# A change to a kernel

A Trainium2 kernel in raw Bass. Each change is traced through the code before it is run; then its result is given, and at the end why.

## The inputs

From the reference program:

~~~python
D_MODEL = 1024
BATCH = 1
SEQ = 512
DEPTH = 2
GRID_W = 64
CTX_LEN = 256
EPS = 1e-6
N_MOD = 6
F32 = jnp.float32
SSD_HEADS = 8
SSD_HEAD_DIM = 64
SSD_INNER = SSD_HEADS * SSD_HEAD_DIM
SSD_GROUPS = 2
SSD_STATE = 64
SSD_CONV_W = 3
SSD_CHUNK = 128
SSD_CONV_DIM = SSD_INNER + 2 * SSD_GROUPS * SSD_STATE
DIFF_HEADS = 4
DIFF_QK_DIM = 32
DIFF_V_DIM = 2 * DIFF_QK_DIM
DIFF_INNER = DIFF_HEADS * DIFF_V_DIM
MLA_HEADS = 4
MLA_Q_LORA = 192
MLA_KV_LORA = 128
MLA_NOPE = 64
MLA_ROPE = 32
MLA_V = 64
MLA_INNER = MLA_HEADS * MLA_V
MIX_WIDTH = SSD_INNER + DIFF_INNER + MLA_INNER
SSD_COLS = 2 * SSD_INNER + 2 * SSD_GROUPS * SSD_STATE + 2 * SSD_HEADS
DIFF_COLS = 3 * DIFF_HEADS * DIFF_V_DIM
MLA_COLS = MLA_Q_LORA + MLA_KV_LORA + MLA_ROPE
IN_COLS = SSD_COLS + DIFF_COLS + MLA_COLS
N_EXPERTS = 16
EC_CAPACITY = 2
EXPERT_FF = 1024
ROPE_BASE = 10000.0
Q_BLOCK = 128
kernel_name = 'hybrid_ssd_diffattn_mla_ecmoe_dit'
~~~

The reference program's inputs, by name, type and shape:

~~~text
x: float32 [1, 512, 1024]
c: float32 [1, 1024]
ctx: float32 [1, 256, 1024]
c_ctx: float32 [1024]
ada_w: float32 [2, 1024, 6144]
ada_b: float32 [2, 6144]
norm_mix_pre: float32 [2, 1024]
norm_mix_post: float32 [2, 1024]
norm_ffn_pre: float32 [2, 1024]
norm_ffn_post: float32 [2, 1024]
w_in: float32 [2, 1024, 2416]
ssd_conv_w: float32 [2, 3, 768]
ssd_conv_b: float32 [2, 768]
ssd_a_log: float32 [2, 2, 8]
ssd_dt_bias: float32 [2, 2, 8]
ssd_d: float32 [2, 8]
ssd_norm: float32 [2, 512]
diff_lam_q1: float32 [2, 32]
diff_lam_k1: float32 [2, 32]
diff_lam_q2: float32 [2, 32]
diff_lam_k2: float32 [2, 32]
diff_subln: float32 [2, 64]
mla_q_norm: float32 [2, 192]
mla_w_q_up: float32 [2, 192, 384]
mla_kv_norm: float32 [2, 128]
mla_w_kv_up: float32 [2, 128, 512]
w_out: float32 [2, 1024, 1024]
router_w: float32 [2, 1024, 16]
router_b: float32 [2, 16]
w_gate: float32 [2, 16, 1024, 1024]
w_up: float32 [2, 16, 1024, 1024]
w_down: float32 [2, 16, 1024, 1024]
~~~

## The kernel

This version passes the check below. Parts that the changes do not touch are left out, as marked.

~~~python
import math
from contextlib import ExitStack
import numpy as np
import concourse.bass as bass
from concourse import mybir
ALU = mybir.AluOpType
ACT = mybir.ActivationFunctionType
F32 = mybir.dt.float32
U32 = mybir.dt.uint32
AX_X = mybir.AxisListType.X
P = 128
D = 1024
KD = D // P
DEPTH = 2
CTX, SEQ, GRID_W = 256, 512, 64
TOK = CTX + SEQ
NT = TOK // P
CT = CTX // P
# ... lines 19 to 22 left out
CONV_T = (SI + 2 * SG * SN) // P
DH, DQ, DV = 4, 32, 64
MH, MQL, MKL, MN, MR, MV = 4, 192, 128, 64, 32, 64
MQK = MN + MR
# ... lines 27 to 32 left out
NE, FF = 16, 1024
CAP_L, CAP_C = 2 * SEQ // NE, 2 * CTX // NE
BLK = 512
# ... lines 36 to 40 left out
K_ID, K_TRU, K_TRL, K_ROT, K_ONE = (i * P for i in range(5))
K_COS = 5 * P
K_SIN = K_COS + SEQ
K_EPS = K_SIN + SEQ
K_MAP = K_EPS + 1
K_TWO = K_MAP + 4
K_SEG = K_TWO + 2
K_GRP = K_SEG + 7
K_ROW = K_GRP + SG
K_END = K_ROW + 3
R_ADAB, R_MPRE, R_FPRE, R_MPOST, R_FPOST = 0, 48, 56, 64, 72
R_CW, R_CB, R_QN, R_KVN, R_SN, R_SUB, R_C = 80, 98, 104, 106, 107, 111, 112
B_ALOG, B_DTB, B_DSK, B_RB, B_LAM, B_END = 0, 16, 32, 40, 56, 184
# ... lines 54 to 82 left out
    for i, base in enumerate((CTX, CTX + SEQ // 2)):
# ... lines 84 to 89 left out
def query_tiles(l):
    return list(range(NT)) if l < DEPTH - 1 else list(range(CT, NT))
def spans(t):
    return ((0, CTX),) if t < CT else ((0, 512), (512, TOK))
def stored(l):
    return sum(len(query_tiles(i)) for i in range(l + 1))
# ... lines 96 to 101 left out
def job_plan():
    at, n = {}, 0
    for l in range(DEPTH):
        q = len(query_tiles(l))
        for name, c in [("par", 1), ("ada0", 4), ("h", NT),
                        ("qk", 4), ("rot", 4), ("v", 2), ("datt", 4 * DH * q),
                        ("mla", 3), ("ada1", 4), ("mlaT", 3), ("mq", MH), ("mrot", MH + 1), ("mk", MH), ("mv", 2),
                        ("matt", 3 * MH * q),
                        ("ada2", 4), ("xbc", CONV_T), ("cum", 1), ("acT", 2), ("z0", 1), ("xT", NT),
                        ("gm", 2), ("rb", 1), ("tail", 3 * q), ("lg", 1), ("aT", 1), ("idx", 1),
                        ("gf", 2)]:
            at[l, name] = n
            n += c
    return at
def att_job(base, maps, n, u, kind, m=0):
    def start(i):
        return base + maps + i * (maps + 1) + max(0, i - 1)
    if kind == "score":
        return base + m if u == 0 else start(u - 1) + m
# ... lines 121 to 126 stand in the diff
        order += [("mix", c + 1)] * (c + 1 < n) + [("out", c)] + [("turn", c - 2)] * (c >= 2)
# ... lines 128 to 157 left out
def expert_turns(b):
# ... lines 159 to 164 stand in the diff
    def tile(self, j):
        return self.ps[j % NSLOT]
    def fill(self, j):
        return self.s_full[j % NSLOT], 1
    def free(self, j):
        return self.s_free[j % NSLOT], 1
    def filled(self, j, turn=0):
        return self.s_full[j % NSLOT], turn + (j // NSLOT + 1)
    def freed(self, j, turn=0):
        return self.s_free[j % NSLOT], turn + (j // NSLOT + 1)
    def empty(self, j, turn=0):
        return (self.s_free[j % NSLOT], turn + j // NSLOT) if j >= NSLOT else self.first
class Tally:
    def __init__(self):
        self.n = {}
    def next(self, sem, k=1):
        self.n[sem.name] = self.n.get(sem.name, 0) + k
        return sem, self.n[sem.name]
# ... lines 183 to 189 stand in the diff
        def sem(name):
            return ctx.enter_context(nc.semaphore(name))
        ring = [sb(f"ring{i}", KD * BLK) for i in range(RING)]
        X = sb("resid", NT * D)
        K = sb("const", K_END)
        wqu = sb("w_q_up", DEPTH * 2 * MH * MQK)
        wkv = sb("w_kv_up", DEPTH * MH * (MN + MV))
        wrt = sb("w_router", DEPTH * KD * NE)
        pack = sb("pack", DEPTH * P)
        par = sb("par", DEPTH * P)
        rowp = sb("rowp", DEPTH * B_END)
        sc = sb("silu_c", KD * 32)
        mrow = [sb(f"mod_rows{i}", BLK) for i in range(2)]
        mraw = sb("mod_raw", 96)
# ... lines 204 to 207 left out
        dummy = sb("mark", 8)
        ssum, rstd = sb("ssum", 64), sb("rstd", 64)
# ... lines 210 to 213 left out
        A = sb("arena", arena_cols)
        ps = [ctx.enter_context(nc.psum_tensor(f"ps{i}", [P, 1024], F32)) for i in range(NSLOT)]
        ring_full = [sem(f"ring_full{i}") for i in range(RING)]
        half_used = sem("half_used")
        s_load, s_x, s_late = sem("first_loads"), sem("residual_loads"), sem("late_loads")
        s_out, s_zero, s_dtw = sem("out_stored"), sem("pack_zeroed"), sem("dt_columns")
        s_xst, x_back = sem("residual_stored"), [sem(f"residual_back{t}") for t in range(NT)]
        J = Slots(ps, [sem(f"ps_full{i}") for i in range(NSLOT)], [sem(f"ps_free{i}") for i in range(NSLOT)],
                  (s_load, 16 * N_FIRST))
        dve_step, act_step = sem("dve_step"), sem("act_step")
        dve_ph, act_ph, pool_ph = sem("dve_phase"), sem("act_phase"), sem("pool_phase")
        S = {n: sem(n) for n in [
            "silu_ready", "mod_rows", "xn_ready", "h_ready", "lam_dots", "lam_exps", "qk_roped", "q_split",
            "negmax", "prob_ready", "o_ss", "o_rstd", "lat_ss", "lat_rstd", "lat_scaled", "kr_ready", "kr_all",
# ... lines 228 to 234 stand in the diff
            "gu_ctx", "gu_lat", "hid_turned", "hid_ctx_turned", "rows_turned", "down_lat", "down_ctx", "blocks_used",
            "silu_ctx", "silu_lat", "hid_ctx", "hid_lat", "hidT_lat", "hidT_ctx", "rows_mod", "y_lat", "y_ctx"]}
        extra_full = [sem(f"extra_full{i}") for i in range(EXTRA)]
        s_fzero, s_hst = sem("sum_rows_zeroed"), sem("rows_stored")
# ... lines 239 to 241 left out
        def kc(c, n=P):
            return K[:, c:c + n]
        ident, ones, eps = kc(K_ID), kc(K_ONE), K[:, K_EPS:K_EPS + 1]
        def Xt(t):
            return X[:, t * D:(t + 1) * D]
# ... lines 247 to 249 left out
        def view(ap, **kw):
            (k, n), = kw.items()
            return ap.rearrange(f"p ({k} n) -> p {k} n", **{k: n})
        def spread(ap, n, axis, shape):
            return ap.unsqueeze(axis).to_broadcast(shape)
        hT = view(ar(0, KD * TOK), k=KD)
# ... lines 256 to 258 left out
        xn = [ar(a1 + i * D, D) for i in range(2)]
        junk = ar(a1 + 2 * D, D)
# ... lines 261 to 268 left out
        QT, KT = view(ar(a1, MH * TOK), h=MH), view(ar(a1 + MH * TOK, MH * TOK), h=MH)
# ... lines 270 to 280 left out
        XC = 640 + SG
        XB = view(xr(0, CONV_T * TOK), m=CONV_T)
# ... lines 283 to 290 left out
        SB, BC = view(ar(a6, 1024), h=SH), ar(a6 + 1024, TOK)
# ... lines 292 to 306 left out
        Fa = view(ar(NT * D, NT * D), t=NT)
# ... lines 308 to 314 left out
        slots, rows, nearer_ = ar(16352, 6 * 48), ar(16640, 3 * NE), ar(16688, NE)
        GBf = [ar(b1 + i * D, D) for i in range(2)]
        diagf = [view(ar(b1 + (2 + i) * D, D), k=KD) for i in range(2)]
        sq_f = ar(b1 + 4 * D, D)
        par_l = [par[:, l * P:(l + 1) * P] for l in range(DEPTH)]
        row_l = [rowp[:, l * B_END:(l + 1) * B_END] for l in range(DEPTH)]
        mod3 = mod[:, :].rearrange("p (m s) -> p m s", s=2)
        cA, cF, cGm, cGf = (coef[:, 16 * i:16 * i + 16].rearrange("p (k s) -> p k s", s=2) for i in range(4))
# ... lines 323 to 326 left out
        sum_hbm = [nc.dram_tensor(f"expert_sums{l}", (TOK, D), F32).ap() for l in range(DEPTH)]
        x_hbm = nc.dram_tensor("residual", (TOK, D), F32).ap()
# ... lines 329 to 340 left out
        zero = A[:, arena_cols - 256:arena_cols]
        row_no, row_gate = small[:, 0:32].bitcast(U32), small[:, 32:64]
        BLOCKS, LET_GO = expert_blocks()
        def expert_block(l, n):
            b, turn = n % XRING, n // XRING + 1
            if b < RING:
                return ring[b], ring_full[b], 16 * (block_base(l) // RING + PRE_BLOCKS // RING + turn)
            return extra[b - RING], extra_full[b - RING], 16 * (l * expert_turns(b) + turn)
# ... lines 349 to 361 stand in the diff
                    return
                if 7 <= b < 15:
                    sp.wait_ge(half_used, l * 12 + b - 2)
# ... lines 365 to 369 left out
                name, k = {4: ("qk", 3), 5: ("v", 1), 6: ("mla", 2), 15: ("xbc", 3),
# ... lines 371 to 410 stand in the diff
                srcs = [aw[:, :, b * BLK:(b + 1) * BLK] for b in range(4)]
                srcs += [wi[:, :, c:c + n] for c, n in ((COL_QK, 512), (COL_V, 256), (COL_MLA, MLA_COLS))]
                srcs += [aw[:, :, b * BLK:(b + 1) * BLK] for b in range(4, 12)]
# ... lines 414 to 440 stand in the diff
                        sp.wait_ge(*let_go(l - 1, [n for n in range(6 * NE) if n % XRING == b][-1]))
                    sp.dma_start(ringv(jl + b)[:, :, 0:src.shape[2]], src).then_inc(ring_full[(jl + b) % RING], 16)
# ... lines 443 to 462 left out
        def _(pool):
# ... lines 464 to 468 left out
            def phase():
                pool.memset(dummy[0:1, 0:1], 0.0).then_inc(pool_ph, 1)
                for s in (pool_ph, dve_ph, act_ph):
                    pool.wait_ge(*g.next(s))
# ... lines 473 to 480 left out
            def add_rows(l, e):
# ... lines 482 to 491 left out
                if ctx_on:
# ... lines 493 to 500 stand in the diff
                    pool.tensor_copy(KT[MN:MQK, h, :], KT[MN:MQK, 0, :]).then_inc(S["kr_all"], 1)
# ... lines 502 to 532 left out
                    src = x_hbm[tiles, :] if l else (T["ctx"][0, tiles, :] if t < CT
                                                     else T["x"][0, (t - CT) * P:(t - CT + 1) * P, :])
# ... lines 535 to 550 left out
                if l + 1 < DEPTH:
                    for i, t in enumerate(q):
# ... lines 553 to 562 stand in the diff
                for s in (act_ph, dve_ph, pool_ph):
                    act.wait_ge(*a.next(s))
            def log_exp_table():
                act.preload_act_table_set("natural_log_exp_and_others")
            def rsqrt(dst, src, n_feat, signal):
                act.activation(dst, src, ACT.Ln, bias=eps, scale=1.0 / n_feat).then_inc(act_step, 1)
                act.wait_ge(*a.next(act_step))
                act.activation(dst, dst, ACT.Exp, scale=-0.5).then_inc(signal, 1)
# ... lines 571 to 573 left out
            def square(t, junk_):
                act.activation(junk_, Xt(t), ACT.Square, accum_out=ssum[:, 56 + t:57 + t]).then_inc(act_step, 1)
                act.wait_ge(*a.next(act_step))
            def latent_norms():
                act.wait_ge(*a.next(S["lat_ss"]))
                act.activation(rstd[:, 0:NT], ssum[:, 0:NT], ACT.Ln, bias=eps, scale=1.0 / MQL)
                act.activation(rstd[:, 8:8 + NT], ssum[:, 8:8 + NT], ACT.Ln, bias=eps, scale=1.0 / MKL).then_inc(act_step, 1)
# ... lines 581 to 606 stand in the diff
                act.wait_ge(*a.next(act_step))
                act.activation(rstd[:, r], rstd[:, r], ACT.Exp, scale=-0.5).then_inc(act_step, 1)
# ... lines 609 to 628 stand in the diff
# ... lines 629 to 648 left out
            for l in range(DEPTH):
                def jb(n):
                    return JOB[l, n]
                rw, pc, q = row_l[l], par_l[l], query_tiles(l)
# ... lines 653 to 671 stand in the diff
# ... lines 672 to 674 left out
                    copy_out(QK[:, m, c:TOK], J.tile(jb("qk") + m)[:, c:TOK], jb("qk") + m, scale=DQ ** -0.5 if m < 2 else 1.0)
                def split_queries(h):
                    for m in range(2):
                        i = 2 * (h % 2) + m
                        act.activation(QS[:, i, tq:TOK], QK[:, h // 2, tq:TOK], ACT.Copy,
                                       scale=K[:, K_MAP + i:K_MAP + i + 1]).then_inc(S["q_split"], 1)
# ... lines 681 to 821 left out
                def normed(i):
                    act.wait_ge(*a.next(S["x_ready"]))
                    square(q[i], rn)
                    residual_rstd(q[i], q[i] + 1)
                    norm_tile(htok[:, q[i], :], q[i])
# ... lines 827 to 882 left out
                for t in q:
# ... lines 884 to 901 stand in the diff
            dve.wait_ge(s_load, 16 * N_FIRST)
            TT = dve.tensor_tensor
            def phase():
# ... lines 905 to 916 stand in the diff
# ... lines 917 to 938 left out
            def parameters(l):
# ... lines 940 to 944 left out
                for i in range(2):
                    dve.tensor_scalar(fac[:, 4 + i:5 + i], pc[:, R_SUB:R_SUB + 1], 1.0 - LINIT[l], None, ALU.mult)
# ... lines 947 to 953 stand in the diff
                dve.wait_ge(*v.next(dve_step))
            def coefficients(l, which):
                for dst, m0, col, one in which:
                    ins = dve.scalar_tensor_tensor(dst, mod3[:, m0:m0 + 8, :], one,
                                                   par_l[l][:, col:col + 8].unsqueeze(2).to_broadcast([P, KD, 2]),
                                                   ALU.add, ALU.mult)
# ... lines 960 to 967 stand in the diff
                rw, pc, q = row_l[l], par_l[l], query_tiles(l)
                nq, t0 = len(q), q[0]
# ... lines 970 to 980 stand in the diff
# ... lines 981 to 1033 left out
                R = slice(MN, MQK)
# ... lines 1035 to 1052 left out
                def mla_finish(u, h, t, j):
                    dve.tensor_scalar(matt[:, t, 256 + h * MV:256 + (h + 1) * MV], J.tile(j)[:, 0:MV],
                                      rcol[:, 2 * (u % 2):2 * (u % 2) + 1], None, ALU.mult).then_inc(*J.free(j))
# ... lines 1056 to 1062 stand in the diff
                dve.scalar_tensor_tensor(dts[1], dts[0], -1.0, dts[0], ALU.mult, ALU.min).then_inc(S["dt_neg"], 1)
                dve.wait_ge(*v.next(S["dt_exp"]))
                dve.tensor_scalar(dts[2], dts[1], 1.0, None, ALU.add).then_inc(S["dt_w"], 1)
# ... lines 1066 to 1086 left out
                dve.tensor_scalar(dts[1], DTV, 1e-30, None, ALU.max).then_inc(S["dt_floor"], 1)
                dve.wait_ge(*v.next(S["dt_log"]))
                dve.tensor_scalar(dts[1], dts[1], -1.0, None, ALU.mult).then_inc(S["log_ready"], 1)
# ... lines 1090 to 1123 left out
                for t in q:
                    ins = TT(view(Y[:, t, :], h=SH), view(XT[:, t, 0:SI], h=SH),
# ... lines 1126 to 1132 stand in the diff
                def nearer(i):
# ... lines 1134 to 1180 left out
                        dve.tensor_copy(HS[d], ps[3][:, 768:1024]).then_inc(S["rec_out"], 1)
# ... lines 1182 to 1351 left out
                if l + 1 < DEPTH:
                    dve.wait_ge(s_late, 16 * N_LATE)
# ... lines 1354 to 1369 stand in the diff
            pe.wait_ge(s_load, 16 * N_FIRST)
            mm = pe.matmul
            def phase(n):
                for s in (dve_ph, act_ph, pool_ph):
                    pe.wait_ge(*w_.next(s, n))
# ... lines 1375 to 1386 stand in the diff
            def token_major(j, w, tiles, n, stride):
                pe.wait_ge(*J.empty(j))
# ... lines 1389 to 1394 left out
            def turn_tile(j, src, n=KD):
                pe.wait_ge(*J.empty(j))
                o = J.tile(j)
                for k in range(n):
                    ins = pe.transpose(o[:, k * P:(k + 1) * P], src(k), ident)
                ins.then_inc(*J.fill(j))
            def attention(l, heads, base, maps, score, P_of, PT_of, v_of):
# ... lines 1402 to 1424 left out
                for u in range(n):
# ... lines 1426 to 1429 left out
                              n_keys(units[u][1]) // P)
# ... lines 1431 to 1455 stand in the diff
                o = J.tile(j)
                for hf in range(2):
# ... lines 1458 to 1469 stand in the diff
                wb, q = block_base(l), query_tiles(l)
# ... lines 1471 to 1489 stand in the diff
                    pe.wait_ge(*J.empty(j))
# ... lines 1491 to 1534 left out
                R = slice(MN, MQK)
# ... lines 1536 to 1700 left out
                pe.wait_ge(S["rec_out"], r0 + 2 * NT)
# ... lines 1702 to 1708 stand in the diff
                pe.wait_ge(*J.empty(j))
                for k in range(KD):
                    mm(J.tile(j)[0:NE, 0:2], wr[:, k, :], mod3[:, 24 + k, :], start=k == 0, stop=False)
                mm(J.tile(j)[0:NE, 0:2], row_l[l][0:1, B_RB:B_RB + NE], ones[0:1, 0:2], start=False, stop=True)\
# ... lines 1713 to 1882 left out
                phase(1)
# ... lines 1884 to 1890 stand in the diff
          'mla_kv_norm', 'mla_w_kv_up', 'w_out', 'router_w', 'router_b', 'w_gate', 'w_up', 'w_down']
def kernel(**inputs):
# ... lines 1893 to 1895 left out
    arrays, T = {}, {}
# ... lines 1897 to 1900 left out
        T[name] = nc.dram_tensor("in_" + name, arrays["in_" + name].shape, F32, kind="ExternalInput").ap()
# ... lines 1902 to 1905 left out
~~~

## The check

Each version is built for the chip and then run in the instruction-level simulator with its race detector on. The run must end, and the outputs must be finite and agree with the reference within bounds. A version can fail by a data race, a semaphore race, a deadlock, NaN or inf, wrong values, a read of memory that it has not written, or a refusal by the build. The simulator fills memory that was never written with NaN and refuses most reads of bytes that still belong to an earlier tile.

## Change 1, to the kernel above

~~~diff
--- before.py
+++ after.py
@@ -121,6 +121,10 @@
     if kind == "turn":
         return start(u) + (maps if u + 1 < n else 0)
     return base + n * (maps + 2) - 1 if u == n - 1 else att_job(base, maps, n, u + 1, "turn") + 1
+def ada_job(l, part, b):
+    return JOBS[l, f"ada{part}"] + b + (NT if l == 0 and part == 0 and b >= 2 else 0)
+def turn_job(t):
+    return JOBS[0, "h"] - 2 + t
 def tail_job(base, n, kind, i):
     order = [("mix", 0)]
     for c in range(n):
@@ -159,6 +163,7 @@
     return len([n for n in range(6 * NE) if n % XRING == b])
 def block_base(l):
     return l * RING * (PRE_BLOCKS // RING + expert_turns(0))
+JOBS = job_plan()
 class Slots:
     def __init__(self, ps, s_full, s_free, first):
         self.ps, self.s_full, self.s_free, self.first = ps, s_full, s_free, first
@@ -183,7 +188,7 @@
 N_PACK, N_ROWS, N_UPS = 17, 8, 4
 N_FIRST, N_LATE = 1 + N_PACK + N_ROWS, N_UPS + (DEPTH - 1) * (N_PACK + N_ROWS + N_UPS)
 def build(nc, T, out):
-    JOB = job_plan()
+    JOB = JOBS
     with ExitStack() as ctx:
         def sb(name, cols, dt=F32):
             return ctx.enter_context(nc.sbuf_tensor(name, [P, cols], dt))
@@ -228,7 +233,7 @@
             "q_roped", "conv_mid", "xbc_ready", "dt_exp", "dt_w", "dt_ln", "neg_a", "la_ready",
             "dt_neg", "turned_cums", "spread_cums", "decayed",
             "cb_full", "cb_out", "seg_full_f", "seg_full_b", "seg_out_f", "seg_out_b", "z_full", "z_out", "z_ready",
-            "y_full", "y_out", "rec_full", "rec_out", "gated", "dt_floor", "dt_log", "log_ready", "cb_dots", "x_ready", "coef_ready", "ac_ready",
+            "y_full", "y_out", "rec_full", "rec_out", "gated", "dt_floor", "dt_log", "log_ready", "cb_dots", "x_ready", "coef_ready", "x_rstd", "ac_ready",
             "dec_exp", "w_ready", "mask_ready", "xw_ready", "g_rstd", "diag_ready", "m_rstd",
             "router_exp", "aff_ready", "topk_ready", "ft_ready", "routed", "wr_scaled", "top_found", "gates_spread",
             "out_ready",
@@ -349,13 +354,46 @@
         def let_go(l, n):
             name, k = LET_GO[n]
             return S[name], l * LET_GO_COUNT[name] + k
+        def small_loads(load, l, pack_to=None, rows_to=None, ups_to=None):
+            pk = pack[:, l * P:(l + 1) * P]
+            def rows(at, src, n):
+                load(pk[at:at + n, :], src.rearrange("(r c) -> r c", c=P), pack_to)
+            if pack_to is not None:
+                rows(R_C, T["c"][0], KD)
+                rows(R_C + KD, T["c_ctx"], KD)
+                rows(R_ADAB, T["ada_b"][l], 48)
+                for at, nm in ((R_MPRE, "norm_mix_pre"), (R_FPRE, "norm_ffn_pre"), (R_MPOST, "norm_mix_post"),
+                               (R_FPOST, "norm_ffn_post")):
+                    rows(at, T[nm][l], KD)
+                for w in range(3):
+                    rows(R_CW + CONV_T * w, T["ssd_conv_w"][l, w], CONV_T)
+                rows(R_CB, T["ssd_conv_b"][l], CONV_T)
+                rows(R_QN, T["mla_q_norm"][l, 0:P], 1)
+                load(pk[R_QN + 1:R_QN + 2, 0:MQL - P], T["mla_q_norm"][l:l + 1, P:MQL], pack_to)
+                rows(R_KVN, T["mla_kv_norm"][l], 1)
+                rows(R_SN, T["ssd_norm"][l], 4)
+                for i in range(2):
+                    load(pk[R_SUB:R_SUB + 1, i * DV:(i + 1) * DV], T["diff_subln"][l:l + 1, :], pack_to)
+            if rows_to is not None:
+                for at, n, nm in ((B_ALOG, 16, "ssd_a_log"), (B_DTB, 16, "ssd_dt_bias"), (B_DSK, 8, "ssd_d"),
+                                  (B_RB, 16, "router_b"), (B_LAM, 32, "diff_lam_q1"), (B_LAM + 32, 32, "diff_lam_k1"),
+                                  (B_LAM + 64, 32, "diff_lam_q2"), (B_LAM + 96, 32, "diff_lam_k2")):
+                    src = T[nm][l]
+                    if n == 16 and nm != "router_b":
+                        src = src.rearrange("a b -> (a b)")
+                    load(row_l[l][:, at:at + n], src.partition_broadcast(P), rows_to)
+            if ups_to is not None:
+                wq = wqu[:, l * 2 * MH * MQK:(l + 1) * 2 * MH * MQK]
+                load(wq[:, 0:MH * MQK], T["mla_w_q_up"][l, 0:P, :], ups_to)
+                load(wq[0:MQL - P, MH * MQK:2 * MH * MQK], T["mla_w_q_up"][l, P:MQL, :], ups_to)
+                load(wkv[:, l * 512:(l + 1) * 512], T["mla_w_kv_up"][l], ups_to)
+                load(view(wrt[:, l * KD * NE:(l + 1) * KD * NE], k=KD),
+                     T["router_w"][l].rearrange("(k p) n -> p k n", p=P), ups_to)
         block = ctx.enter_context(nc.Block())
         @block.sync
         def _(sp):
-            count = {}
             def load(dst, src, signal):
                 sp.dma_start(dst, src).then_inc(signal, 16)
-                count[signal.name] = count.get(signal.name, 0) + 1
             def block_used(l, b):
                 if b < 4:
                     sp.wait_ge(half_used, l * 12 + b + 1)
@@ -371,40 +409,6 @@
                            16: ("xbc", 5), 18: ("tail", 0), 19: ("tail", 0)}[b]
                 j = tail_job(JOB[l, "tail"], n, "out", n - 1) if b >= 18 else JOB[l, name] + k
                 sp.wait_ge(*J.filled(j))
-            def small_loads(l, rows_to, ups_to):
-                pk = pack[:, l * P:(l + 1) * P]
-                def rows(at, src, n):
-                    load(pk[at:at + n, :], src.rearrange("(r c) -> r c", c=P), rows_to)
-                if rows_to is not None:
-                    rows(R_C, T["c"][0], KD)
-                    rows(R_C + KD, T["c_ctx"], KD)
-                    rows(R_ADAB, T["ada_b"][l], 48)
-                    for at, nm in ((R_MPRE, "norm_mix_pre"), (R_FPRE, "norm_ffn_pre"), (R_MPOST, "norm_mix_post"),
-                                   (R_FPOST, "norm_ffn_post")):
-                        rows(at, T[nm][l], KD)
-                    for w in range(3):
-                        rows(R_CW + CONV_T * w, T["ssd_conv_w"][l, w], CONV_T)
-                    rows(R_CB, T["ssd_conv_b"][l], CONV_T)
-                    rows(R_QN, T["mla_q_norm"][l, 0:P], 1)
-                    load(pk[R_QN + 1:R_QN + 2, 0:MQL - P], T["mla_q_norm"][l:l + 1, P:MQL], rows_to)
-                    rows(R_KVN, T["mla_kv_norm"][l], 1)
-                    rows(R_SN, T["ssd_norm"][l], 4)
-                    for i in range(2):
-                        load(pk[R_SUB:R_SUB + 1, i * DV:(i + 1) * DV], T["diff_subln"][l:l + 1, :], rows_to)
-                    for at, n, nm in ((B_ALOG, 16, "ssd_a_log"), (B_DTB, 16, "ssd_dt_bias"), (B_DSK, 8, "ssd_d"),
-                                      (B_RB, 16, "router_b"), (B_LAM, 32, "diff_lam_q1"), (B_LAM + 32, 32, "diff_lam_k1"),
-                                      (B_LAM + 64, 32, "diff_lam_q2"), (B_LAM + 96, 32, "diff_lam_k2")):
-                        src = T[nm][l]
-                        if n == 16 and nm != "router_b":
-                            src = src.rearrange("a b -> (a b)")
-                        load(row_l[l][:, at:at + n], src.partition_broadcast(P), rows_to)
-                if ups_to is not None:
-                    wq = wqu[:, l * 2 * MH * MQK:(l + 1) * 2 * MH * MQK]
-                    load(wq[:, 0:MH * MQK], T["mla_w_q_up"][l, 0:P, :], ups_to)
-                    load(wq[0:MQL - P, MH * MQK:2 * MH * MQK], T["mla_w_q_up"][l, P:MQL, :], ups_to)
-                    load(wkv[:, l * 512:(l + 1) * 512], T["mla_w_kv_up"][l], ups_to)
-                    load(view(wrt[:, l * KD * NE:(l + 1) * KD * NE], k=KD),
-                         T["router_w"][l].rearrange("(k p) n -> p k n", p=P), ups_to)
             for l in range(DEPTH):
                 jl = block_base(l)
                 aw, wi, wo = (T[n][l].rearrange("(k p) n -> p k n", p=P) for n in ("ada_w", "w_in", "w_out"))
@@ -414,27 +418,12 @@
                 srcs += [wi[:, :, c:c + n] for c, n in ((COL_X, 512), (COL_B, 256), (COL_Z, 512))]
                 srcs += [wo[:, :, b * BLK:(b + 1) * BLK] for b in range(2)]
                 for b, src in enumerate(srcs):
-                    if l == 0:
-                        if b == 0:
-                            load(K[:, :], T["const"], s_load)
-                        if b == 1:
-                            sp.wait_ge(s_zero, 2)
-                            small_loads(0, s_load, None)
-                            assert count[s_load.name] == N_FIRST
-                        if b == 2:
-                            for t in range(NT):
-                                load(Xt(t), T["ctx"][0, t * P:(t + 1) * P, :] if t < CT
-                                     else T["x"][0, (t - CT) * P:(t - CT + 1) * P, :], s_x)
-                        if b == 4:
-                            small_loads(0, None, s_late)
-                            sp.wait_ge(s_zero, 4)
-                            for l1 in range(DEPTH):
-                                for t in query_tiles(l1):
-                                    sp.dma_start(sum_hbm[l1][t * P:(t + 1) * P, :].rearrange("p (a n) -> p a n", n=256),
-                                                 zero.unsqueeze(1).to_broadcast([P, 4, 256])).then_inc(s_fzero, 16)
-                            for l1 in range(1, DEPTH):
-                                small_loads(l1, s_late, s_late)
-                            assert count[s_late.name] == N_LATE
+                    if l == 0 and b == 0:
+                        load(K[:, :], T["const"], s_load)
+                        for t in range(NT):
+                            load(Xt(t), T["ctx"][0, t * P:(t + 1) * P, :] if t < CT
+                                 else T["x"][0, (t - CT) * P:(t - CT + 1) * P, :], s_x)
+                        small_loads(load, 0, rows_to=s_load)
                     if b >= RING:
                         block_used(l, b - RING)
                     elif l:
@@ -493,8 +482,19 @@
                     pool.wait_ge(S["y_ctx"], l * NE + e + 1)
                     pool.indirect_dma_start(quarters_sum[l], at_rows(e, NE), y_c[e % 2], None, compute_op=ALU.add)\
                         .then_inc(put_ctx, 16)
+            def load(dst, src, signal):
+                pool.dma_start(dst, src).then_inc(signal, 16)
             for l in range(DEPTH):
                 phase()
+                if l == 0:
+                    small_loads(load, 0, ups_to=s_late)
+                    for l1 in range(1, DEPTH):
+                        small_loads(load, l1, s_late, s_late, s_late)
+                    pool.wait_ge(s_zero, 4)
+                    for l1 in range(DEPTH):
+                        for t in query_tiles(l1):
+                            pool.dma_start(sum_hbm[l1][t * P:(t + 1) * P, :].rearrange("p (a n) -> p a n", n=256),
+                                           zero.unsqueeze(1).to_broadcast([P, 4, 256])).then_inc(s_fzero, 16)
                 phase()
                 pool.wait_ge(*g.next(S["kr_ready"]))
                 for h in range(1, MH):
@@ -553,10 +553,11 @@
                         if t in query_tiles(l + 1):
                             pool.wait_ge(S["x_ready"], nq + i + 1)
                             pool.dma_start(x_hbm[t * P:(t + 1) * P, :], Xt(t)).then_inc(s_xst, 16)
-                phase()
         @block.scalar
         def _(act):
             a = Tally()
+            act.wait_ge(s_zero, 2)
+            small_loads(lambda dst, src, signal: act.dma_start(dst, src).then_inc(signal, 16), 0, pack_to=s_load)
             act.wait_ge(s_load, 16 * N_FIRST)
             def phase():
                 act.activation(dummy[0:1, 1:2], K[0:1, 0:1], ACT.Copy).then_inc(act_ph, 1)
@@ -581,26 +582,23 @@
                 act.wait_ge(*a.next(act_step))
                 act.activation(rstd[:, 0:NT], rstd[:, 0:NT], ACT.Exp, scale=-0.5)
                 act.activation(rstd[:, 8:8 + NT], rstd[:, 8:8 + NT], ACT.Exp, scale=-0.5).then_inc(S["lat_rstd"], 1)
+            def rows_out(l, part, b):
+                act.wait_ge(half_used, l * 12 + 4 * part + b + 1)
+                if 4 * part + b >= 2:
+                    act.wait_ge(*J.filled(ada_job(l, part, b - 2) if b >= 2 else ada_job(l, part - 1, b + 2)))
+                act.activation(mrow[b % 2][:, :], J.tile(ada_job(l, part, b))[:, 0:BLK], ACT.Copy).then_inc(S["mod_rows"], 1)
+            def columns_out(l, part, b):
+                j, c = ada_job(l, part, b), 8 * (4 * part + b)
+                act.wait_ge(*J.filled(j))
+                act.activation(mraw[:, c:c + 8], J.tile(j)[:, BLK:BLK + 8], ACT.Copy).then_inc(*J.free(j))
             def modulation(l, part):
                 for b in range(5):
-                    j = JOB[l, f"ada{part}"] + b
-                    if l == 0 and part == 0 and b == 2:
-                        act.wait_ge(s_x, 16 * NT)
-                        for t in range(NT):
-                            square(t, junk)
                     if part == 1 and b == 1:
                         latent_norms()
                     if b < 4:
-                        n = l * 12 + 4 * part + b + 1
-                        act.wait_ge(half_used, n)
-                        if 4 * part + b >= 2:
-                            before = JOB[l, f"ada{part}"] + b - 2 if b >= 2 else JOB[l, f"ada{part - 1}"] + b + 2
-                            act.wait_ge(*J.filled(before))
-                        act.activation(mrow[b % 2][:, :], J.tile(j)[:, 0:BLK], ACT.Copy).then_inc(S["mod_rows"], 1)
+                        rows_out(l, part, b)
                     if b >= 1:
-                        act.wait_ge(*J.filled(j - 1))
-                        c = 8 * (4 * part + b - 1)
-                        act.activation(mraw[:, c:c + 8], J.tile(j - 1)[:, BLK:BLK + 8], ACT.Copy).then_inc(*J.free(j - 1))
+                        columns_out(l, part, b - 1)
             def residual_rstd(t0, t1):
                 r = slice(56 + t0, 56 + t1)
                 act.activation(rstd[:, r], ssum[:, r], ACT.Ln, bias=eps, scale=1.0 / D).then_inc(act_step, 1)
@@ -609,20 +607,38 @@
                 act.wait_ge(*a.next(act_step))
             def norm_tile(dst, t):
                 act.activation(dst, Xt(t), ACT.Copy, scale=rstd[:, 56 + t:57 + t]).then_inc(S["xn_ready"], 1)
-            def modulate(dst, j, c_scale, c_shift, s):
-                act.wait_ge(*J.filled(j))
-                for k in range(KD):
-                    ins = act.activation(dst[:, k, :], J.tile(j)[:, k * P:(k + 1) * P], ACT.Identity,
-                                         bias=c_shift[:, k, s:s + 1], scale=c_scale[:, k, s:s + 1])
-                ins.then_inc(*J.free(j))
-            def conditioning(l):
-                act.wait_ge(*J.freed(JOB[l, "par"]))
+            def modulate(dst, src, k, s):
+                return act.activation(dst, src, ACT.Identity, bias=mod3[:, k, s:s + 1], scale=cA[:, k, s:s + 1])
+            def first_rows():
+                act.wait_ge(*J.freed(JOB[0, "par"]))
                 act.wait_ge(s_zero, 1)
                 act.activation(view(sc[:, :], k=KD)[:, :, 0:2],
-                               par_l[l][:, R_C:R_C + 16].rearrange("p (s k) -> p k s", s=2), ACT.Silu)\
+                               par_l[0][:, R_C:R_C + 16].rearrange("p (s k) -> p k s", s=2), ACT.Silu)\
                     .then_inc(S["silu_ready"], 1)
                 log_exp_table()
-                modulation(l, 0)
+                act.wait_ge(s_x, 16 * NT)
+                for t in range(NT):
+                    square(t, sq_f)
+                residual_rstd(0, NT)
+                rows_out(0, 0, 0)
+                norm_tile(Fa[:, 0, :], 0)
+                rows_out(0, 0, 1)
+                columns_out(0, 0, 0)
+                norm_tile(Fa[:, 1, :], 1)
+                columns_out(0, 0, 1)
+                for t in range(2, NT):
+                    norm_tile(Fa[:, t, :], t)
+                rows_out(0, 0, 2)
+                rows_out(0, 0, 3)
+                columns_out(0, 0, 2)
+                columns_out(0, 0, 3)
+                for t in range(NT):
+                    act.wait_ge(*J.freed(turn_job(t)))
+                act.wait_ge(S["coef_ready"], 1)
+                for k in range(KD // 2, KD):
+                    for s, c0, c1 in ((1, 0, CTX), (0, CTX, TOK)):
+                        ins = modulate(hT[:, k, c0:c1], hT[:, k, c0:c1], k, s)
+                ins.then_inc(S["h_ready"], 1)
             def softmax(l, heads, base, maps, P_of, PT_of, after_exps=None):
                 units = [(h, t) for h in range(heads) for t in query_tiles(l)]
                 n = len(units)
@@ -653,19 +669,19 @@
                 nq = len(q)
                 ctx_on = l < DEPTH - 1
                 if l == 0:
-                    conditioning(0)
-                def h_tile(t):
-                    if l == 0 and t == 1:
-                        act.wait_ge(S["coef_ready"], 1)
-                    modulate(hT[:, :, t * P:(t + 1) * P], jb("h") + t, cA, mod3[:, 0:8, :], 1 if t < CT else 0)
-                residual_rstd(0, NT)
-                for t in range(NT):
-                    if t >= 2:
-                        act.wait_ge(*J.filled(jb("h") + t - 2))
-                    norm_tile(xn[t % 2], t)
-                    if t % 2 == 0 and t:
-                        h_tile(t - 1)
-                h_tile(NT - 1)
+                    first_rows()
+                else:
+                    act.wait_ge(S["coef_ready"], l + 1)
+                    for b in (0, 2, 4):
+                        j = jb("h") + b
+                        act.wait_ge(*J.filled(j))
+                        for i in range(4 if b == 0 else 2):
+                            if b == 0:
+                                ins = modulate(hT[:, i, 0:CTX], J.tile(j)[:, i * CTX:(i + 1) * CTX], i, 1)
+                            else:
+                                ins = modulate(hT[:, 2 * b - 4 + i, CTX:TOK], J.tile(j)[:, i * SEQ:(i + 1) * SEQ],
+                                               2 * b - 4 + i, 0)
+                        ins.then_inc(*J.free(j))
                 phase()
                 act.wait_ge(*a.next(S["lam_dots"]))
                 act.activation(lam[:, 132:134], lam[:, 128:130], ACT.Exp).then_inc(S["lam_exps"], 1)
@@ -884,18 +900,26 @@
                     act.dma_start(Fa[:, t, :], sum_hbm[l][t * P:(t + 1) * P, :]).then_inc(sum_loaded[t], 16)
                 for s in range(2):
                     copy_out(GBf[s], J.tile(jb("gf") + s)[:, :], jb("gf") + s)
-                if ctx_on:
-                    conditioning(l + 1)
-                for t in q:
+                def summed(t):
                     act.wait_ge(sum_loaded[t], 16 * (l + 1 if t >= CT else 1))
                     act.activation(sq_f, Fa[:, t, :], ACT.Square, accum_out=ssum[:, t:t + 1]).then_inc(act_step, 1)
                     act.wait_ge(*a.next(act_step))
-                rsqrt(rstd[:, q[0]:NT], ssum[:, q[0]:NT], D, S["m_rstd"])
+                    rsqrt(rstd[:, t:t + 1], ssum[:, t:t + 1], D, S["m_rstd"])
+                def residual(t):
+                    act.wait_ge(*a.next(S["x_ready"]))
+                    square(t, sq_f)
+                    rsqrt(rstd[:, 56 + t:57 + t], ssum[:, 56 + t:57 + t], D, S["x_rstd"])
+                for i, t in enumerate(q):
+                    summed(t)
+                    if ctx_on:
+                        if i < 4:
+                            rows_out(l + 1, 0, i)
+                        if 1 <= i <= 4:
+                            columns_out(l + 1, 0, i - 1)
+                        if i:
+                            residual(q[i - 1])
                 if ctx_on:
-                    for t in q:
-                        act.wait_ge(*a.next(S["x_ready"]))
-                        square(t, sq_f)
-                phase()
+                    residual(q[-1])
         @block.vector
         def _(dve):
             v = Tally()
@@ -905,12 +929,8 @@
                 dve.memset(dummy[0:1, 4:5], 0.0).then_inc(dve_ph, 1)
                 for s in (dve_ph, act_ph, pool_ph):
                     dve.wait_ge(*v.next(s))
-            def modulate(dst, j, c_scale, c_shift, s):
-                dve.wait_ge(*J.filled(j))
-                TT(dst, view(J.tile(j)[:, :], k=KD), c_scale[:, :, s].unsqueeze(2).to_broadcast([P, KD, P]),
-                   ALU.mult).then_inc(*J.free(j))
-                dve.wait_ge(*J.freed(j))
-                return TT(dst, dst, c_shift[:, :, s].unsqueeze(2).to_broadcast([P, KD, P]), ALU.add)
+            def modulate(dst, src, k, s):
+                return dve.tensor_scalar(dst, src, cA[:, k, s:s + 1], mod3[:, k, s:s + 1], ALU.mult, ALU.add)
             def attend(l, base, maps, heads, weigh, finish):
                 units = [(h, t) for h in range(heads) for t in query_tiles(l)]
                 n = len(units)
@@ -947,7 +967,7 @@
                 dve.memset(fac[:, 6:8], 1.0)
             def add_bias(l, part, b0, b1):
                 for b in range(4):
-                    dve.wait_ge(*J.freed(JOB[l, part] + b))
+                    dve.wait_ge(*J.freed(ada_job(l, part, b)))
                 TT(mod3[:, 4 * b0:4 * b1, :], mraw[:, 8 * b0:8 * b1].rearrange("p (m s) -> p m s", s=2),
                    par_l[l][:, R_ADAB + 4 * b0:R_ADAB + 4 * b1].unsqueeze(2).to_broadcast([P, 4 * (b1 - b0), 2]),
                    ALU.add).then_inc(dve_step, 1)
@@ -960,8 +980,9 @@
                 ins.then_inc(dve_step, 1)
                 dve.wait_ge(*v.next(dve_step))
             def first_modulation(l):
-                add_bias(l, "ada0", 0, 4)
+                add_bias(l, 0, 0, 4)
                 coefficients(l, ((cA, 8, R_MPRE, 1.0),))
+                dve.memset(dummy[0:1, 5:6], 0.0).then_inc(S["coef_ready"], 1)
             for l in range(DEPTH):
                 def jb(n):
                     return JOB[l, n]
@@ -970,11 +991,17 @@
                 ctx_on = l < DEPTH - 1
                 if l == 0:
                     parameters(0)
+                    for t in range(NT):
+                        dve.wait_ge(*J.filled(turn_job(t)))
+                        dve.tensor_copy(hT[:, :, t * P:(t + 1) * P], view(J.tile(turn_job(t))[:, :], k=KD))\
+                            .then_inc(*J.free(turn_job(t)))
                     first_modulation(0)
-                    dve.memset(dummy[0:1, 5:6], 0.0).then_inc(S["coef_ready"], 1)
-                for t in range(0, NT, 2):
-                    modulate(hT[:, :, t * P:(t + 1) * P], jb("h") + t, cA, mod3[:, 0:8, :],
-                             1 if t < CT else 0).then_inc(S["h_ready"], 1)
+                    for t in range(NT):
+                        dve.wait_ge(*J.freed(turn_job(t)))
+                    for k in range(KD // 2):
+                        for s, c0, c1 in ((1, 0, CTX), (0, CTX, TOK)):
+                            ins = modulate(hT[:, k, c0:c1], hT[:, k, c0:c1], k, s)
+                    ins.then_inc(S["h_ready"], 1)
                 phase()
                 for i in range(2):
                     c = B_LAM + 64 * i
@@ -1056,7 +1083,7 @@
                 attend(l, jb("matt"), 1, MH, mla_weigh, mla_finish)
                 phase()
                 if l == 0:
-                    dve.wait_ge(s_fzero, 16 * NT)
+                    dve.wait_ge(s_fzero, 16 * stored(DEPTH - 1))
                 TT(view(dts[0], t=NT), view(DTV, t=NT),
                    rw[:, B_DTB:B_DTB + 16].unsqueeze(1).to_broadcast([P, NT, 16]), ALU.add).then_inc(dve_step, 1)
                 dve.wait_ge(*v.next(dve_step))
@@ -1126,7 +1153,7 @@
                              db[:, t, :].unsqueeze(2).to_broadcast([P, SH, SP]), ALU.mult)
                 ins.then_inc(dve_step, 1)
                 dve.wait_ge(*v.next(dve_step))
-                add_bias(l, "ada2", 4, 12)
+                add_bias(l, 2, 4, 12)
                 coefficients(l, ((cGm, 16, R_MPOST, 0.0), (cF, 32, R_FPRE, 1.0), (cGf, 40, R_FPOST, 0.0)))
                 c0, r0 = stored(l) - nq, 2 * NT * l
                 gates = gate_order(q)
@@ -1354,16 +1381,34 @@
                     parameters(l + 1)
                 for s in range(2):
                     dve.wait_ge(*J.freed(jb("gf") + s))
-                dve.wait_ge(*v.next(S["m_rstd"]))
-                for t in q:
+                def normed(t):
+                    dve.wait_ge(*v.next(S["x_rstd"]))
+                    dve.tensor_scalar(Fa[:, t, :], Xt(t), rstd[:, 56 + t:57 + t], None, ALU.mult).then_inc(S["xn_ready"], 1)
+                def turned_out(b):
+                    j = JOB[l + 1, "h"] + b
+                    dve.wait_ge(*J.filled(j))
+                    for i in range(4 if b == 1 else 2):
+                        if b == 1:
+                            ins = modulate(hT[:, 4 + i, 0:CTX], J.tile(j)[:, i * CTX:(i + 1) * CTX], 4 + i, 1)
+                        else:
+                            ins = modulate(hT[:, 2 * b - 4 + i, CTX:TOK], J.tile(j)[:, i * SEQ:(i + 1) * SEQ], 2 * b - 4 + i, 0)
+                    ins.then_inc(*J.free(j))
+                for i, t in enumerate(q):
+                    dve.wait_ge(*v.next(S["m_rstd"]))
                     dve.scalar_tensor_tensor(Fa[:, t, :], Fa[:, t, :], rstd[:, t:t + 1], GBf[1 if t < CT else 0],
                                              ALU.mult, ALU.mult).then_inc(dve_step, 1)
                     dve.wait_ge(*v.next(dve_step))
                     TT(Xt(t), Xt(t), Fa[:, t, :], ALU.add).then_inc(S["x_ready"] if l + 1 < DEPTH else S["out_ready"], 1)
+                    if l + 1 < DEPTH:
+                        dve.wait_ge(*v.next(S["x_ready"]))
+                        if i:
+                            normed(q[i - 1])
                 if l + 1 < DEPTH:
-                    dve.wait_ge(*v.next(S["x_ready"], nq))
                     first_modulation(l + 1)
-                phase()
+                    turned_out(1)
+                    normed(q[-1])
+                    turned_out(3)
+                    turned_out(5)
         @block.tensor
         def _(pe):
             w_ = Tally()
@@ -1375,12 +1420,10 @@
             def arrived(j, turn=0):
                 pe.wait_ge(ring_full[j % RING], turn + (j // RING + 1) * 16)
                 return ringv(j)
-            def feature_major(j, w, col, n, t0=0, late=None):
+            def feature_major(j, w, col, n, t0=0):
                 pe.wait_ge(*J.empty(j))
                 o = J.tile(j)
                 for c0, c1 in ((t0 * P, 512), (512, TOK)):
-                    if late and c0 == 512:
-                        late()
                     for k in range(KD):
                         ins = mm(o[0:n, c0:c1], w[:, k, col:col + n], hT[:, k, c0:c1], start=k == 0, stop=k == KD - 1)
                 ins.then_inc(*J.fill(j))
@@ -1431,25 +1474,29 @@
                     if u:
                         values(u - 1)
                 values(n - 1)
+            def block_rows(l, part, blk, b):
+                sc3 = view(sc[:, :], k=KD)
+                j = ada_job(l, part, b)
+                pe.wait_ge(*J.empty(j))
+                o = J.tile(j)
+                w = arrived(blk + b)
+                for k in range(KD):
+                    r = 32 * (k % 4)
+                    ins = mm(o[r:r + 32, 0:BLK], sc3[:, k, :], w[:, k, :], start=k < 4, stop=k >= 4)
+                ins.then_inc(half_used, 1)
+            def block_columns(l, part, b):
+                j = ada_job(l, part, b)
+                pe.wait_ge(*w_.next(S["mod_rows"]))
+                for c in range(4):
+                    ins = mm(J.tile(j)[:, BLK + 2 * c:BLK + 2 * c + 2], mrow[b % 2][:, c * P:(c + 1) * P],
+                             kc(K_TWO, 2), start=True, stop=True)
+                ins.then_inc(*J.fill(j))
             def modulation(l, part, blk):
-                sc3 = view(sc[:, :], k=KD)
                 for b in range(5):
-                    j = JOB[l, f"ada{part}"] + b
                     if b < 4:
-                        pe.wait_ge(*J.empty(j))
-                        o = J.tile(j)
-                        w = arrived(blk + b)
-                        for k in range(KD):
-                            r = 32 * (k % 4)
-                            ins = mm(o[r:r + 32, 0:BLK], sc3[:, k, :], w[:, k, :], start=k < 4, stop=k >= 4)
-                        ins.then_inc(half_used, 1)
+                        block_rows(l, part, blk, b)
                     if b >= 1:
-                        pe.wait_ge(*w_.next(S["mod_rows"]))
-                        o = J.tile(j - 1)
-                        for c in range(4):
-                            ins = mm(o[:, BLK + 2 * c:BLK + 2 * c + 2], mrow[(b - 1) % 2][:, c * P:(c + 1) * P],
-                                     kc(K_TWO, 2), start=True, stop=True)
-                        ins.then_inc(*J.fill(j - 1))
+                        block_columns(l, part, b - 1)
             def gate_rows(j, dg):
                 pe.wait_ge(*w_.next(S["diag_ready"]))
                 pe.wait_ge(*J.empty(j))
@@ -1458,12 +1505,37 @@
                     ins = mm(o[:, hf * 512:(hf + 1) * 512], ones, dg[:, 4 * hf:4 * hf + 4, :].rearrange("p k n -> p (k n)"),
                              start=True, stop=True)
                 ins.then_inc(*J.fill(j))
-            def conditioning(l):
+            def parameters_turned(l):
                 j = JOB[l, "par"]
                 pe.wait_ge(*J.empty(j))
                 pe.transpose(J.tile(j)[:, 0:P], pack[:, l * P:(l + 1) * P], ident).then_inc(*J.fill(j))
+            def first_rows():
+                parameters_turned(0)
                 pe.wait_ge(*w_.next(S["silu_ready"]))
-                modulation(l, 0, block_base(l))
+                block_rows(0, 0, 0, 0)
+                block_rows(0, 0, 0, 1)
+                block_columns(0, 0, 0)
+                block_columns(0, 0, 1)
+                for t in range(NT):
+                    pe.wait_ge(*w_.next(S["xn_ready"]))
+                    turn_tile(turn_job(t), lambda k: Fa[:, t, k * P:(k + 1) * P])
+                block_rows(0, 0, 0, 2)
+                block_rows(0, 0, 0, 3)
+                block_columns(0, 0, 2)
+                block_columns(0, 0, 3)
+                pe.wait_ge(*w_.next(S["h_ready"], 2))
+            def normed_rows_turned(base):
+                for t in range(NT):
+                    pe.wait_ge(*w_.next(S["xn_ready"]))
+                    for k in range(KD):
+                        b, at = (k // 4, (k % 4) * CTX + t * P) if t < CT else (2 + k // 2, (k % 2) * SEQ + (t - CT) * P)
+                        if t in (0, CT) and k % (4 if t < CT else 2) == 0:
+                            pe.wait_ge(*J.empty(base + b))
+                        ins = pe.transpose(J.tile(base + b)[:, at:at + P], Fa[:, t, k * P:(k + 1) * P], ident)
+                        if t in (CT - 1, NT - 1) and k % (4 if t < CT else 2) == (3 if t < CT else 1):
+                            ins.then_inc(*J.fill(base + b))
+                for b in range(6):
+                    pe.wait_ge(*J.freed(base + b))
             for l in range(DEPTH):
                 def jb(n):
                     return JOB[l, n]
@@ -1471,19 +1543,12 @@
                 nq, t0 = len(q), q[0]
                 ctx_on = l < DEPTH - 1
                 if l == 0:
-                    conditioning(0)
-                for t in range(NT):
-                    pe.wait_ge(*w_.next(S["xn_ready"]))
-                    turn_tile(jb("h") + t, lambda k: xn[t % 2][:, k * P:(k + 1) * P])
-                pe.wait_ge(*w_.next(S["h_ready"], 2))
-                pe.wait_ge(*J.freed(jb("h") + 1))
-                pe.wait_ge(*J.freed(jb("h") + 3))
-                def last_tiles():
-                    pe.wait_ge(*w_.next(S["h_ready"]))
-                    pe.wait_ge(*J.freed(jb("h") + 5))
+                    first_rows()
+                else:
+                    normed_rows_turned(jb("h"))
                 w = arrived(wb + 4)
                 for m in range(4):
-                    feature_major(jb("qk") + m, w, m * P, P, t0 if m < 2 else 0, last_tiles if m == 0 else None)
+                    feature_major(jb("qk") + m, w, m * P, P, t0 if m < 2 else 0)
                 for m in range(4):
                     j = jb("rot") + m
                     pe.wait_ge(*J.freed(jb("qk") + m))
@@ -1702,7 +1767,7 @@
                 pe.wait_ge(S["z_out"], z0 + nq - 1)
                 for s in range(2):
                     gate_rows(jb("gm") + s, diag[s])
-                phase(4 if l == 0 else 5)
+                phase(4)
                 wo = [arrived(wb + 18), arrived(wb + 19)]
                 wr = view(wrt[:, l * KD * NE:(l + 1) * KD * NE], k=KD)
                 j = jb("rb")
@@ -1884,7 +1949,8 @@
                 for s in range(2):
                     gate_rows(jb("gf") + s, diagf[s])
                 if ctx_on:
-                    conditioning(l + 1)
+                    parameters_turned(l + 1)
+                    modulation(l + 1, 0, block_base(l + 1))
 _NAMES = ['x', 'c', 'ctx', 'c_ctx', 'ada_w', 'ada_b', 'norm_mix_pre', 'norm_mix_post', 'norm_ffn_pre',
           'norm_ffn_post', 'w_in', 'ssd_conv_w', 'ssd_conv_b', 'ssd_a_log', 'ssd_dt_bias', 'ssd_d', 'ssd_norm',
           'diff_lam_q1', 'diff_lam_k1', 'diff_lam_q2', 'diff_lam_k2', 'diff_subln', 'mla_q_norm', 'mla_w_q_up',
~~~

### Trace

1. The diff in order.
 - `ada_job` and `turn_job` map layer 0's jobs in a new order. `JOBS` becomes global.
 - New semaphore `x_rstd`. `small_loads` takes a load function and three separate targets.
 - SP issues const, X and rows. ACT issues layer 0's pack. Pool issues ups, layer 1's small tensors and the zero fill of `sum_hbm`.
 - Pool, ACT and DVE each lose the phase at layer end. PE takes `phase(4)` in both layers.
 - ACT splits `modulation` into `rows_out` and `columns_out`. `first_rows` normalizes into `Fa` with `sq_f` as junk. Layer 1 modulates from PSUM.
 - ACT's last loop interleaves `summed`, rows, columns and `residual`.
 - DVE copies the turned tiles to `hT`, modulates half in place, waits for `16 * stored(DEPTH - 1)`, and produces layer 1's normed rows.
 - PE reorders layer 0 and adds `normed_rows_turned`. `late` and the second `Silu` go.

2. Job numbers for layer 0. `par` is 0, `ada0` starts at 1, `h` at 5 and `qk` at 11. `ada_job` gives 1, 2, 9, 10 and `turn_job` gives 5-2+t = 3..8. Each of 1..10 occurs once, in PE's issue order: rows 1, rows 2, turns 3..8, rows 9, rows 10. The mapping is a permutation, so the `J` counts stay monotone.

3. Slots for layer 0. Eight banks in two-bank tiles make four slots. Job 4 waits for par (DVE), 5 for job 1 (ACT `columns_out`), 6 for job 2, 7 for job 3 (DVE copy), 8 for 4, 9 for 5, 10 for 6. Each increment of one slot's `s_free` follows the next fill, which follows the previous free, so mixing ACT and DVE on a slot leaves one order.

4. Can layer 0 hang? ACT runs rows 0, norm 0, rows 1, columns 0, norm 1, columns 1, norms 2..5. PE needs `mod_rows` 1 and 2 before `xn_ready` 1..6, and both come. `rows_out(0,0,2)` needs `half_used` 3, after all turns; for their slots the turns need only DVE's copies and ACT's columns. DVE's `parameters(0)` precedes its copies and needs only par. `first_modulation` then waits for jobs 1, 2, 9, 10, whose frees ACT issues before waiting for `coef_ready`. No cycle.

5. Is `mrow` overwritten too soon? `rows_out` with b=2 waits for filled job 1, whose columns read `mrow[0]`; b=3 waits for job 2. In part 1, b=0 waits for `ada_job(0,0,2)` = 9 and b=1 for 10. Correct.

6. Layer 0's in-place modulation. ACT waits for all six turn frees and then `coef_ready` 1, DVE for the frees and its own `dve_step`. DVE writes k 0..3 and ACT k 4..7, each covering 0:256 with s=1 and 256:768 with s=0. The `[P,1]` fp32 scalars are legal for both. PE waits for `h_ready` 2, which needs both increments. This also covers the removed `late` wait.

7. `hT` takes arena 0..6144 and `Fa` 6144..12288, so they do not overlap. `sq_f` is at `b1 + 4 * D`, now written while `zero` (the last 256 columns) must stay zero. `b1` and `arena_cols` are left out, so overlap cannot be decided. No printed line shows one.

8. Load counts. Pack: 3+4+3+1+2+1+1+2 = 17. Rows 8, const 1: 26 = `N_FIRST`. Pool: 4+17+8+4 = 33 = `N_LATE`. ACT waits for `s_zero` 2 before its pack DMAs. Pool's pack DMA for layer 1 precedes its own wait for 4; is pack zeroed? Pool passed `phase()`, which needs `act_ph` 1, and ACT had passed `s_zero` 2. Ordered. Who performs the memsets is left out; DVE's printed start has none.

9. Zero fill: 6+4 = 10 DMAs, 160 increments. DVE now waits for 160, the full total, so no partial count on a shared DMA semaphore is relied on. The removed 96 could be filled by other DMAs.

10. Removed phase. Pool, ACT and DVE each drop exactly one per layer. PE formerly took 4+1+1, then 5+1+1, one of the 5 being the old layer-end phase; now 4+1+1 twice. The counts agree.

11. What did that phase order? Among others, writes of `hT` against expert reads of that region, which the kept phase before it orders too. DVE and ACT now write `hT` only after PE fills an `h` job, later than every expert matmul, and the sums were reloaded before `Fa` changed. Pool still reads X for its stores, but `normed` and `residual` only read X. Closed for the printed accesses.

12. Layer-end loop, i=0: `summed(0)`, `rows_out(1,0,0)`. DVE waits for `m_rstd`, updates X, increments `x_ready`. i=1: ACT does `summed(1)`, rows 1, columns 0, `residual(0)`; DVE updates tile 1, then `normed(0)` waits for `x_rstd` 1. i=5: ACT does `summed(5)`, `residual(4)`, then `residual(5)`. Rows finish at i=3 and columns at i=4. PE's order rows0, rows1, cols0, rows2, cols1 is met at each step. Six `m_rstd` signals meet six waits.

13. Could DVE's `v.next(x_ready)` be a stale threshold, since mix increments it too? Earlier DVE waits are left out. Even if stale, `normed(t)` waits for `x_rstd`, which ACT raises after `a.next(S["x_ready"])` for that tile. DVE's add both writes X and reads `Fa[t]`, and it signals on completion, so overwriting `Fa[t]` is ordered.

14. `normed_rows_turned`: t=0 takes h0 and h1 (ada 0 and 1 freed); t=1 fills both, the last column being 3*256+128+128 = 1024. t=2 takes h2 and h3, then h4 needs h0 freed and h5 needs h1. ACT frees h0 after `coef_ready` 2. DVE raises that after the loop, needing `normed(0..4)` but not PE's t=2. DVE then frees h1 in `turned_out(1)`, and only afterwards does `normed(q[-1])`. PE goes on, fills h2..h5 at t=5, and ACT (2, 4) and DVE (3, 5) free them. No cycle.

15. Indices: b=2..5 hold k = 0,1 / 2,3 / 4,5 / 6,7, and `2*b-4+i` gives these. b=0 and 1 hold k 0..3 and 4..7 for context with s=1. Every element of `hT` is written once. Readers and PE use different slots, so no bank is shared at once. PE waits for six frees before `qk`.

16. Without the second `Silu`, `sc` keeps the first result. Both layers load the same `c` and `c_ctx`, so the value is right, and `silu_ready` is waited on once for one increment. `xn_ready` comes from ACT, then ACT in mix, then DVE, each behind the work its predecessor fed.

17. Weighing. The riskiest access is the early write of `hT` without the layer-end phase; `dve.wait_ge(*J.filled(j))` in `turned_out` and ACT's matching wait close it. The h4-on-h0 dependency closes by `coef_ready` preceding `turned_out(3)`. The residual risk is the unseen place of `sq_f` against `zero`. The forecast is that the version passes.

Verdict before the run: it passes the check (chance of passing: 77 in 100).

### Result

The version passed the check. It also gave the right result on a Trainium2 chip.

## Why change 1 passed

A near version failed with a semaphore race:

~~~text
SemaphoreRace: DVE (I-3732) waits for semaphore $218 sum_rows_zeroed >= 96, which can be met by Pool (I-580) (incremented it to 16), Pool (I-581) (incremented it to 32), Pool (I-582) (incremented it to 48), Pool (I-583) (incremented it to 64), Pool (I-584) (incremented it to 80), Pool (I-585) (incremented it to 96) and also by Pool (I-584) (incremented it to 80), Pool (I-585) (incremented it to 96), Pool (I-586) (incremented it to 112), Pool (I-587) (incremented it to 128), Pool (I-588) (incremented it to 144), Pool (I-589) (incremented it to 160): on hardware the wait may pass after either.
~~~

From that version to this one:

~~~diff
--- before.py
+++ after.py
@@ -1084,5 +1084,5 @@
                 phase()
                 if l == 0:
-                    dve.wait_ge(s_fzero, 16 * NT)
+                    dve.wait_ge(s_fzero, 16 * stored(DEPTH - 1))
                 TT(view(dts[0], t=NT), view(DTV, t=NT),
                    rw[:, B_DTB:B_DTB + 16].unsqueeze(1).to_broadcast([P, NT, 16]), ALU.add).then_inc(dve_step, 1)
~~~

The easiest place to break is the zero fill of `sum_hbm`. Pool now issues it with `pool.dma_start(...).then_inc(s_fzero, 16)`: six tiles for layer 0 and four for layer 1, ten DMAs and 160 increments on one semaphore. `dve.wait_ge(s_fzero, 16 * stored(DEPTH - 1))` waits for 16 * 10 = 160, the whole total, so only one set of increments can meet it.

The near version differs only there. Its `16 * NT` is 96, and the message shows Pool I-580 to I-585 meeting it, or I-584 to I-589. At a count of 96 that increments of later DMAs have filled in part, layer 0 tiles could still be unzeroed. The deciding rule comes from the message, and the Trainium skill's DMA page agrees: with DMAs in flight on one semaphore, increments of later ones can fill an earlier count.

The kernel before the change also waited for 96 with ten DMAs, issued by SP, and passed the check. No printed line orders the last four behind the wait or behind the increments that it counts. Why that version passed is not shown here; the skill page says that completion is not FIFO per issuing engine.

The other moved orders hold in the printed lines: `coef_ready` is raised before the last `normed`, and `turned_out` waits on `J.filled(j)`.

The trace in hindsight. The forecast was right. Step 9 decided it: 6+4 = 10 DMAs, 160 increments, the wait at the full total, and the removed 96 open to increments of other DMAs. The near version's message confirms exactly that. Step 17 nevertheless ranked the early `hT` write as the riskiest access, which no run tested separately.

Recounted: jobs 1 to 10, `N_FIRST` 26, `N_LATE` 33, column 1024, and the slot needs of `h4` and `h5`.

Step 7 rested on the left-out `b1` and `arena_cols`, step 8 on left-out memsets, step 3 on the unprinted `NSLOT`, and step 13 on left-out `x_ready` waits. The right result makes harm from `sq_f` over `zero` unlikely, without showing the addresses.

To carry over. When DMAs that share a semaphore move to another queue, count every increment it will receive and check that each wait at which they may still be in flight asks for the total of all DMAs whose increments are ordered neither after the wait nor after the increments it counts, not for the first few issued.
